# A change to a kernel

A Trainium2 kernel in Tile. Each change is traced through the code before it is run; then its result is given, and at the end why.

## The reference

~~~python
import numpy as np
from scipy.special import erf
def setup_inputs():
    batch, m, k, h, n = 16, 512, 768, 3072, 768
    return {
        "x": np.random.randn(batch, m, k).astype(np.float32),
        "w1": np.random.randn(k, h).astype(np.float32),
        "b1": np.random.randn(h).astype(np.float32),
        "w2": np.random.randn(h, n).astype(np.float32),
    }
def reference(x: np.ndarray, w1: np.ndarray, b1: np.ndarray,
              w2: np.ndarray) -> np.ndarray:
    y = np.matmul(x, w1) + b1
    y = 0.5 * y * (1.0 + erf(y / np.sqrt(2.0)))
    return np.matmul(y, w2).astype(np.float32)
import numpy as _np_drawn
_drawn = setup_inputs
def setup_inputs():
    _np_drawn.random.seed(137043012)
    return _drawn()
~~~

## The kernel

This version passes the check below.

~~~python
from contextlib import ExitStack
import concourse.bass as bass
import concourse.tile as tile
from concourse import bass_utils, mybir
from concourse._compat import with_exitstack
from concourse.masks import make_identity
FP32 = mybir.dt.float32
F16 = mybir.dt.float16
P = 128
ADD = mybir.AluOpType.add
SUB = mybir.AluOpType.subtract
GELU = mybir.ActivationFunctionType.Gelu
PSUM = bass.MemoryType.PSUM
B11, B21, T1, B22, T3, T2, T4 = range(7)
RAW = {B11: (0, 0), T1: (0, 1), B21: (1, 0), B22: (1, 1)}
@with_exitstack
def kernel_body(
    ctx: ExitStack,
    tc: tile.TileContext,
    x: bass.AP,
    w1: bass.AP,
    b1: bass.AP,
    w2: bass.AP,
    out: bass.AP,
):
    nc = tc.nc
    B, M, K = x.shape
    H = w1.shape[1]
    N = w2.shape[1]
    R = B * M
    SB = 1024
    RH = SB // 2
    nsb = R // SB
    KQ = K // P // 2
    NH = H // P // 2
    N2 = N // 2
    NU = RH // P
    xr = x.rearrange("b (s p) k -> p (b s) k", p=P)
    orr = out.rearrange("b (s p) n -> p (b s) n", p=P)
    w1r = w1.rearrange("(kc p) c -> p kc c", p=P)
    w2r = w2.rearrange("(hc s p) n -> p s hc n", s=2, p=P)
    NQ = NH // 2
    N4 = N2 // 2
    FQ = 2 * N4
    wp = ctx.enter_context(tc.tile_pool(name="wp", bufs=1))
    pp = ctx.enter_context(tc.tile_pool(name="pp", bufs=1, space=PSUM))
    dp = ctx.enter_context(tc.tile_pool(name="dp", bufs=1, space=bass.MemoryType.DRAM))
    w1s = [dp.tile([P, 7 * KQ * P], F16, name=f"w1s{n}") for n in range(NH)]
    w2s = {(p, q): dp.tile([P, NQ, N4], F16, name=f"w2s{p}{q}")
           for p in range(1, 8) for q in range(1, 8)}
    ONE = 2
    WB = NQ * N4
    SBUFS = NH * RH
    LB = NQ * 2 * P
    RING = 10
    PAR = 2 * RH * N2 // P
    GR = 4 * NH * RH
    XT_N, XS_N = 4 * KQ * RH, 3 * KQ * RH
    WT_N = 7 * KQ * P
    W2_N = 2 * NH * N4
    GS_N = NH * P
    o_pw = 2 * GR
    o_wt = o_pw + 3 * 1024
    o_tmp = o_wt + 3 * WT_N
    o_x0 = o_tmp + 8 * RH
    o_x1 = o_x0 + W2_N + 2 * GS_N + W2_N
    o_w2 = o_x1 + XT_N + XS_N
    o_ring = o_wt + 2 * WT_N
    o_sum = o_ring + RING * WB
    o_lev = o_sum + 2 * SBUFS
    o_par = o_lev + 8 * LB
    assert XT_N + XS_N <= o_x1 - o_x0 and 2 * GS_N + PAR <= XT_N and W2_N <= XS_N
    assert 2 * XT_N + XS_N + 2 * WT_N + 3 * K <= GR
    arena = wp.tile([P, max(o_w2 + 4 * W2_N, o_par + 4 * PAR)], F16, name="arena")
    def cut(off, n, pattern=None, **dims):
        ap = arena[:, off:off + n]
        return ap.rearrange(pattern, **dims) if pattern else ap
    def halves(off):
        return [cut(off + h * (GR // 2), GR // 2, "p (c a r) -> p c a r", c=NH, a=2)
                for h in range(2)]
    Gs = [halves(0), halves(GR)]
    def g_of(sb):
        return Gs[min(sb, 1)]
    def xt_at(off):
        return cut(off, XT_N, "p (a c r) -> p a c r", a=2, c=2 * KQ)
    def xs_at(off):
        return [cut(off + k * (XS_N // 3), XS_N // 3, "p (c r) -> p c r", c=KQ)
                for k in range(3)]
    XTs = {0: xt_at(o_x0), 1: xt_at(o_x1)}
    XSs = {0: xs_at(o_x0 + XT_N), 1: xs_at(o_x1 + XT_N)}
    for sb in range(2, nsb):
        XTs[sb] = xt_at(sb % 2 * XT_N)
        XSs[sb] = xs_at(2 * XT_N)
    def wt_at(off):
        return cut(off, WT_N)
    def w1_raw(wt):
        return wt[:, 0:4 * KQ * P].rearrange("p (k c) -> p k c", c=2 * P)
    def w1_op(wt, slot):
        raw = wt[:, 0:4 * KQ * P].rearrange("p (a k b c) -> p a b k c", a=2, k=KQ, b=2)
        if slot in RAW:
            return raw[:, RAW[slot][0], RAW[slot][1]]
        return wt[:, slot * KQ * P:(slot + 1) * KQ * P].rearrange("p (k c) -> p k c", c=P)
    o_wt2 = 2 * XT_N + XS_N
    wt_own = [wt_at(o_wt + k * WT_N) for k in range(3)]
    W2P = 2 * W2_N
    o_far = [o_w2 + W2P, o_w2 + W2P + WT_N, o_w2 + W2P + 2 * WT_N, o_w2 + W2P - WT_N]
    slots = dict(enumerate([wt_at(o_wt + k * WT_N) for k in range(3)] + [wt_at(o) for o in o_far]))
    slots.update({7: slots[0], 8: slots[1], 9: slots[2], 10: slots[3], 11: slots[4]})
    wt_late = [wt_at(o_wt2), wt_at(o_wt2 + WT_N)] + wt_own[:2]
    wt_far = [wt_at(o_lev + 8 * RH + k * WT_N) for k in range(3)]
    assert 8 * RH + 3 * WT_N <= 8 * LB
    xh_late = [cut(o_wt2 + 2 * WT_N + k * K, K) for k in range(3)]
    pws = [cut(o_pw + k * 1024, 1024).bitcast(FP32) for k in range(3)]
    ring = [cut(o_ring + k * WB, WB, "p (c n) -> p c n", c=NQ) for k in range(RING)]
    GA, GB = [cut(o_sum + k * SBUFS, SBUFS, "p (c r) -> p c r", c=NH) for k in range(2)]
    lev = [[cut(o_lev + (4 * b + k) * LB, LB, "p (c r) -> p c r", c=NQ) for k in range(4)]
           for b in range(2)]
    lev0 = [cut(o_par + PAR + k * LB, LB, "p (c r) -> p c r", c=NQ) for k in range(4)]
    par = [cut(o_par + k * PAR, PAR).bitcast(FP32).rearrange(
        "p (r t h n) -> p r t h n", r=2, t=2, h=2) for k in range(4)]
    def tmp_at(off):
        return cut(off, 4 * RH).bitcast(FP32).rearrange("p (a r) -> p a r", a=2)
    tmps = [tmp_at(o_par + 3 * k * PAR) for k in range(2)]
    tmps0 = [tmp_at(o_lev + 4 * k * RH) for k in range(2)]
    tmps1 = [tmp_at(o_tmp + 4 * k * RH) for k in range(2)]
    o_stage = o_wt + PAR
    stage = [cut(o_stage + k * WB, WB, "p (c n) -> p c n", c=NQ)
             for k in range((o_x0 - o_stage) // WB)]
    w2rows = [cut(o_w2 + k * W2P, W2P, "p (c n) -> p c n", c=NH) for k in range(2)]
    w2v = {}
    for k, pair in enumerate(((B11, T3), (B21, B22))):
        for m, slot in enumerate(pair):
            w2v[slot] = w2rows[k][:, :, m * N2:(m + 1) * N2].rearrange("p c (h n) -> p h c n", h=2)
    for slot, off in ((T2, o_x0), (T1, o_x0 + W2_N + 2 * GS_N), (T4, o_x1 + XT_N)):
        w2v[slot] = cut(off, W2_N, "p (h c n) -> p h c n", h=2, c=NH)
    GS = [cut(o, GS_N, "p (c r) -> p c r", c=NH)
          for o in (o_x0 + W2_N, o_x0 + W2_N + GS_N, o_x1, o_x1 + GS_N)]
    osbs = [[cut(o + a * 2 * N, 2 * N).bitcast(FP32) for a in range(2)]
            for o in (o_wt, o_x1 + 2 * GS_N)]
    par02, par04, par1, par4 = [cut(o, PAR).bitcast(FP32).rearrange(
        "p (r t h n) -> p r t h n", r=2, t=2, h=2)
        for o in (o_wt, o_x1, 2 * XT_N, o_x1 + 2 * GS_N)]
    par11 = cut(o_w2, W2P).bitcast(FP32).rearrange("p (c n) -> p c n", c=NH)[:, 0:8, 0:N4].rearrange(
        "p (r t h) n -> p r t h n", r=2, t=2)
    osbs1 = [[cut(XT_N + 6 * N + k % 2 * 2 * N2, 2 * N2).bitcast(FP32),
              cut(XT_N + k % 3 * 2 * N, 2 * N).bitcast(FP32)] for k in range(NU)]
    def strip(h, a, c, r):
        return Gs[0][h][:, c:c + NQ, a, r:r + 2 * P]
    def wb_at(off):
        return cut(off, WB, "p (c n) -> p c n", c=NQ)
    S = [strip(0, a, c, r) for r in (0, 2 * P) for c in (0, NQ) for a in range(2)]
    hyb_lev = [[S[0], S[1], Gs[0][1][:, 0:NQ, 0, 2 * P:RH], S[2]],
               [S[3], S[4], Gs[0][1][:, 0:NQ, 1, 2 * P:RH], S[6]],
               [S[5], S[7], S[0], S[1]],
               [S[2], S[3], S[4], S[6]],
               [S[5], S[0], S[7], S[2]]]
    spare = stage + [wb_at(2 * XT_N + o) for o in
                     (PAR, PAR + WB, XT_N, XT_N + WB)]
    xh_mid = [cut(2 * XT_N + XT_N + 2 * WB + k * K, K) for k in (2, 3, 4, 0, 1)]
    assert XT_N + 2 * WB + 5 * K == GR // 2
    w4 = {7: stage[6], 5: stage[4], 6: stage[5], 4: wb_at(o_x0 + W2_N)}
    hyb_w = [{7: stage[3], 5: stage[0], 6: stage[1], 4: stage[2]}, w4, w4,
             {7: stage[0], 5: stage[1], 6: stage[2], 4: stage[3]},
             {7: stage[6], 5: stage[4], 6: stage[5], 4: stage[1]}]
    b1t = wp.tile([P, 2 * NH], FP32, name="b1t")
    ident = wp.tile([P, P], F16, name="ident")
    bX = [pp.tile([P, 512], FP32, name=f"bX{k}") for k in range(2)]
    bY = [pp.tile([P, 512], FP32, name=f"bY{k}") for k in range(2)]
    bZ = pp.tile([P, 512], FP32, name="bZ")
    bW = pp.tile([P, 512], FP32, name="bW")
    bT = [pp.tile([P, 2 * KQ, P], F16, name=f"bT{k}") for k in range(2)]
    with tc.manual_schedule():
        soon, queue, late, slow = [], [], [], []
        def tt(o, a, b, op):
            nc.vector.tensor_tensor(out=o, in0=a, in1=b, op=op)
        def later(n, f, q=None):
            (queue if q is None else q).append((70 + n * 0.52, f))
        def sums(ns):
            for q in (soon, queue):
                while q and ns >= q[0][0] * 0.6:
                    ns -= q[0][0]
                    q.pop(0)[1]()
        def flush(q):
            while q:
                q.pop(0)[1]()
        wts = {}
        def hi_of(n):
            sb, k = divmod(n, NH)
            return k if sb < ONE else k // 2 + NQ * (k % 2)
        def load_wt(n):
            hi = hi_of(n)
            if n >= NH:
                sb, k = divmod(n, NH)
                wts[n] = wt_far[k - 4] if 4 <= k < 7 else wt_late[(sb + 2 + k - 7 * (k > 6)) % 4]
                nc.sync.dma_start(out=wts[n], in_=w1s[hi][:])
                return
            wts[n] = slots[n]
            nc.gpsimd.dma_start(out=w1_raw(wts[n]), in_=w1r[:, :, 2 * hi * P:2 * (hi + 1) * P])
        def keep(n):
            nc.sync.dma_start(out=w1s[hi_of(n)][:], in_=wts[n])
        def prep_wt(n, ks=()):
            o = {s: w1_op(wts[n], s) for s in range(7)}
            early = ((T3, B22, T1, SUB), (T2, T3, B11, ADD), (T4, B21, T2, SUB), (T1, T1, B11, SUB))
            usual = ((T3, B22, T1, SUB), (T1, T1, B11, SUB), (T2, B22, T1, SUB), (T4, B21, T2, SUB))
            for d, a, b, op in [early[k] for k in ks] if ks else usual:
                later(KQ * P, lambda d=d, a=a, b=b, op=op: tt(o[d], o[a], o[b], op), soon)
        def load_w2(k, c0, c1):
            nc.gpsimd.dma_start(out=w2rows[k][:, c0:c1, :], in_=w2r[:, k, c0:c1, :])
        W2C = 3
        def prep_w2(d, c, q):
            a, b = {T1: (T3, B11), T2: (B22, T1), T3: (B22, T3), T4: (B21, T2)}[d]
            o = [w2v[s][:, :, c:c + W2C, :] for s in (d, a, b)]
            later(2 * W2C * N4, lambda: tt(*o, SUB), q)
        SLOT = {1: B11, 2: B21, 3: B22, 4: T4, 5: T1, 6: T2, 7: T3}
        puts, raws, LAG = [], [], [2]
        def quarters(p):
            w = w2v[SLOT[p]]
            return w[:, 0, 0:NQ, :], w[:, 1, 0:NQ, :], w[:, 0, NQ:NH, :], w[:, 1, NQ:NH, :]
        def split_w2(p, t, q=None, ns=(7, 5, 6, 4)):
            b11, b12, b21, b22 = quarters(p)
            def put(q, src, eng=nc.sync):
                eng.dma_start(out=w2s[p, q][:], in_=src)
            t = {n: spare[k] for n, k in zip((7, 5, 6, 4), t)}
            for n, a, b in ((7, b22, b12), (5, b12, b11), (6, b22, t[5]), (4, b21, t[6])):
                def f(n=n, a=a, b=b):
                    tt(t[n], a, b, SUB)
                    puts.append([LAG[0], lambda eng: put(n, t[n], eng)])
                if n in ns:
                    later(WB, f, slow if q is None else q)
        def load_w2s(m, qs):
            for q in qs:
                nc.sync.dma_start(out=hyb_w[m][q], in_=w2s[HYBRID[m][1], q][:])
        def raw_w2(p):
            b11, _, b21, b22 = quarters(p)
            for n, b in ((1, b11), (2, b21), (3, b22)):
                raws.append(lambda p=p, n=n, b=b: nc.sync.dma_start(out=w2s[p, n][:], in_=b))
        ORDER = (1, 6, 2, 7, 5, 4, 3)
        w2_order = [(ORDER[0], q) for q in (1, 2, 5, 6)]
        for i in range(1, 8):
            for d, q in ((0, 1), (1, 7), (0, 5), (1, 3), (0, 6), (1, 4), (0, 2)):
                if 0 <= i - d < 7:
                    w2_order.append((ORDER[i - d], q))
        w2_at = {pq: n for n, pq in enumerate(w2_order)}
        def ring_of(sb, n):
            return ring[((sb - ONE) * 49 + n) % RING]
        def load_ring(sb, n):
            if n < 49 and sb < nsb:
                nc.sync.dma_start(out=ring_of(sb, n), in_=w2s[w2_order[n]][:])
        xhs = {}
        def xh_of(sb, t):
            if sb < ONE:
                return cut(sb * GR + GR // 2 + t * K, K)
            return xh_mid[t % 5 if t < 5 else t - 5] if sb == ONE else xh_late[t % 3]
        def load_x(sb, t):
            xhs[t] = xh_of(sb, t)
            nc.gpsimd.dma_start(out=xhs[t], in_=xr[:, sb * 8 + t, :])
        def xT_of(sb, t):
            return XTs[sb][:, t // NU, :, (t % NU) * P:(t % NU + 1) * P]
        def transpose_dma(sb, t):
            nc.sync.dma_start_transpose(out=xT_of(sb, t), in_=xhs[t])
        def copy_halves(out, in_):
            for c in (slice(0, KQ), slice(KQ, 2 * KQ)):
                nc.scalar.copy(out=out[:, c, :], in_=in_[:, c, :])
        def transpose_pe(sb, t, copy=nc.scalar.copy):
            for kc in range(2 * KQ):
                nc.tensor.transpose(out=bT[t % 2][:, kc, :], in_=xhs[t][:, kc * P:(kc + 1) * P],
                                    identity=ident[:])
            copy(out=xT_of(sb, t), in_=bT[t % 2][:])
        def blocks(sb):
            XT = XTs[sb]
            return [XT[:, a, c:c + KQ, :] for a in range(2) for c in (0, KQ)]
        def x_sums(sb, q, r=slice(0, RH), ks=range(4)):
            A11, A12, A21, A22 = [a[:, :, r] for a in blocks(sb)]
            S1, S2, S4 = [a[:, :, r] for a in XSs[sb]]
            n = KQ * len(range(RH)[r])
            ops = ((S1, A21, A22, ADD), (S2, S1, A11, SUB), (A21, A11, A21, SUB), (S4, A12, S2, SUB))
            for k in ks:
                later(n, lambda k=k: tt(*ops[k]), q)
        def g_sum(k, U, c0=0, c1=NH, q=None):
            G1, G2 = g_of(U // NU)
            r = slice(U % NU * P, (U % NU + 1) * P)
            g11, g21 = G1[:, c0:c1, 0, r], G1[:, c0:c1, 1, r]
            g12, g22 = G2[:, c0:c1, 0, r], G2[:, c0:c1, 1, r]
            s = [t[:, c0:c1, :] for t in GS]
            a, b, op = ((g21, g22, ADD), (s[0], g11, SUB), (g11, g21, SUB), (g12, s[1], SUB))[k]
            later((c1 - c0) * P, lambda: tt(s[k], a, b, op), q)
        G1, G2 = Gs[1]
        OPERAND = {1: G1[:, :, 0, :], 2: G2[:, :, 0, :], 3: GB, 4: G2[:, :, 1, :],
                   5: GA, 6: GB, 7: G1[:, :, 1, :]}
        HYBRID = ((0, 2), (0, 4), (1, 4), (1, 1), (1, 2))
        def operand(sb, p):
            return OPERAND[p] if sb else Gs[0][1][:, :, p // 4, :]
        def half_sums(c, ks=(0, 1, 2)):
            g11, g21, g22 = G1[:, c, 0, :], G1[:, c, 1, :], G2[:, c, 1, :]
            n = len(range(NH)[c]) * RH
            for k in ks:
                o, a, b, op = ((GA[:, c, :], g21, g22, ADD), (GB[:, c, :], GA[:, c, :], g11, SUB),
                               (g21, g11, g21, SUB))[k]
                later(n, lambda o=o, a=a, b=b, op=op: tt(o, a, b, op))
        def s4_sum(r, h):
            c, rr = slice(h * NQ, (h + 1) * NQ), slice(r * 2 * P, (r + 1) * 2 * P)
            later(NQ * 2 * P, lambda: tt(GB[:, c, rr], G2[:, c, 0, rr], GB[:, c, rr], SUB))
        def lev_of(i):
            return lev[(i - 1) % 2] if i else lev0
        def lev_sums(i, c0=0, c1=NQ, ks=(0, 1, 2, 3), q=None, m=None):
            A = OPERAND[ORDER[i]] if m is None else operand(*HYBRID[m])
            levs = None if m is None else hyb_lev[m]
            a11, a12 = A[:, c0:c1, 0:2 * P], A[:, NQ + c0:NQ + c1, 0:2 * P]
            a21, a22 = A[:, c0:c1, 2 * P:RH], A[:, NQ + c0:NQ + c1, 2 * P:RH]
            s = [t[:, c0:c1, :] for t in (lev_of(i) if levs is None else levs)]
            for k in ks:
                a, b, op = ((a21, a22, ADD), (s[0], a11, SUB), (a11, a21, SUB),
                            (a12, s[1], SUB))[k]
                later((c1 - c0) * 2 * P, lambda k=k, a=a, b=b, op=op: tt(s[k], a, b, op), q)
        class Unit1:
            F = RH
            C = KQ
            def __init__(self, g, sb, k):
                self.g, self.sb, self.k = g, sb, k
                self.hi = hi_of(sb * NH + k)
                self.wt = wts[k if sb < ONE else sb * NH + k]
                self.G = g_of(sb)
                self.XS = XSs[sb]
            def mm(self, p, dst, first, c0, c1):
                A11, A12, A21, A22 = blocks(self.sb)
                a, slot = {1: (A11, B11), 2: (A12, B21), 3: (self.XS[2], B22), 4: (A22, T4),
                           5: (self.XS[0], T1), 6: (self.XS[1], T2), 7: (A21, T3)}[p]
                for c in range(c0, c1):
                    nc.tensor.matmul(out=dst[:, 0:RH], lhsT=w1_op(self.wt, slot)[:, c, :],
                                     rhs=a[:, c, :], start=first and c == 0,
                                     stop=c == self.C - 1, skip_group_check=True)
            def alloc(self):
                self.tmp = (tmps1 if self.sb < ONE else
                            tmps0 if self.sb > ONE and self.k < 4 else tmps)[self.g % 2]
            def c12(self):
                return self.tmp[:, 0, :]
            def c22(self):
                return self.tmp[:, 1, :]
            def right_done(self):
                hi = self.hi
                nc.scalar.activation(out=self.G[1][:, hi, :, :], in_=self.tmp, func=GELU,
                                     bias=b1t[:, 2 * hi + 1:2 * hi + 2])
            def left_done(self, row, bank):
                hi = self.hi
                nc.scalar.activation(out=self.G[0][:, hi, row, :], in_=bank[:, 0:RH], func=GELU,
                                     bias=b1t[:, 2 * hi:2 * hi + 1])
        class Unit2:
            F = N2
            C = NH
            def __init__(self, g, sb, u):
                self.g, self.sb, self.u = g, sb, u
                self.lean = sb > 0
                self.o = osbs1[u - NU] if self.lean else osbs[u % 2]
            def mm(self, p, dst, first, c0, c1):
                if p in (2, 4) or self.lean and p == 1:
                    return
                r = slice(self.u * P, (self.u + 1) * P)
                G1, G2 = g_of(self.sb)
                w = w2v[SLOT[p]]
                for c in range(c0, c1):
                    a = {1: G1[:, c, 0, r], 3: GS[3][:, c, :], 5: GS[0][:, c, :], 6: GS[1][:, c, :],
                         7: GS[2][:, c, :]}[p]
                    nc.tensor.matmul(out=dst[:, 0:N2], lhsT=a, rhs=w[:, :, c, :],
                                     start=first and c == 0, stop=c == self.C - 1,
                                     skip_group_check=True)
            def alloc(self):
                pass
            def rows(self, o):
                return o[:, self.u // 2, self.u % 2].rearrange("p h n -> p (h n)")
            def c12(self):
                return self.o[0] if self.lean else self.o[0][:, N2:N]
            def c22(self):
                return self.o[1][:, N2:N]
            def right_done(self):
                nc.gpsimd.dma_start(out=orr[:, self.sb * 8 + self.u, N2:N], in_=self.o[0]) if self.lean else \
                    nc.sync.dma_start(out=orr[:, self.sb * 8 + self.u, :], in_=self.o[0])
            def left_done(self, row, bank):
                if self.lean and row == 0:
                    return
                if self.lean:
                    tt(self.o[1][:, 0:N2], bank[:, 0:N2], self.rows(par4), ADD)
                else:
                    nc.scalar.copy(out=self.o[row][:, 0:N2], in_=bank[:, 0:N2])
                if row == 1:
                    eng = nc.gpsimd if self.lean else nc.sync
                    eng.dma_start(out=orr[:, self.sb * 8 + NU + self.u, :], in_=self.o[1])
        units3 = {}
        class Unit3:
            F = FQ
            C = 2 * NQ
            def __init__(self, g, sb, i):
                self.g, self.sb, self.i = g, sb, i
                self.p = ORDER[i]
                units3[self.p] = self
                add, dst = {1: (None, 0), 6: (0, 1), 2: (0, 0), 7: (1, 2), 5: (None, 3),
                            3: (1, 1), 4: (2, 0)}[self.p]
                self.add = None if add is None else par[add]
                self.dst = par[dst]
                self.alloc = lambda: None
            def mm(self, q, dst, first, c0, c1, ts=(0, 1)):
                A = OPERAND[self.p]
                s = lev_of(self.i)
                n = w2_at[self.p, q]
                w = ring_of(self.sb, n)
                for c in range(NQ):
                    for t in ts:
                        r = slice(t * P, (t + 1) * P)
                        rr = slice((2 + t) * P, (3 + t) * P)
                        a = {1: A[:, c, r], 2: A[:, NQ + c, r], 4: A[:, NQ + c, rr],
                             3: s[3][:, c, r], 5: s[0][:, c, r], 6: s[1][:, c, r],
                             7: s[2][:, c, r]}[q]
                        nc.tensor.matmul(out=dst[:, t * N4:(t + 1) * N4], lhsT=a,
                                         rhs=w[:, c, :],
                                         start=first and c == 0 and t == ts[0],
                                         stop=c == NQ - 1, skip_group_check=True)
                load_ring(self.sb, n + RING)
            def last(self, banks):
                for t in range(2):
                    self.mm(4, banks[t], True, 0, self.C, (t,))
                    o = self.dst[:, 1, t, 0, :]
                    tt(o, banks[t][:, t * N4:(t + 1) * N4], o, ADD)
                    (nc.sync, nc.scalar)[t].dma_start(out=orr[:, self.sb * 8 + 2 + t, N2:N2 + N4], in_=o)
            def quarter(self, o, r, h):
                return o[:, r, :, h, :]
            def bank(self, b):
                return b[:, 0:FQ].rearrange("p (t n) -> p t n", t=2)
            def c12(self):
                return self.quarter(self.dst, 0, 1)
            def c22(self):
                return self.quarter(self.dst, 1, 1)
            def right_done(self):
                pass
            def store(self, r):
                bottom, right = {2: (0, 0), 3: (0, 1), 4: (1, 0), 5: (1, 1)}[self.p]
                s0 = self.sb * 8 + bottom * NU + 2 * r
                eng = nc.sync if self.sb + 1 == nsb and self.p != 2 else nc.gpsimd
                eng.dma_start(out=orr[:, s0:s0 + 2, right * N2:(right + 1) * N2],
                              in_=self.dst[:, r].rearrange("p t h n -> p t (h n)"))
            def store_quarter(self, r, h):
                s0 = self.sb * 8 + 2 * r
                c0 = N2 + h * N4
                nc.sync.dma_start(out=orr[:, s0:s0 + 2, c0:c0 + N4], in_=self.dst[:, r, :, h, :])
            @property
            def ends(self):
                return self.sb + 1 == nsb and self.p == ORDER[-1]
            def left_done(self, row, bank):
                o = self.quarter(self.dst, row, 0)
                if self.add is None:
                    nc.scalar.copy(out=o, in_=self.bank(bank))
                else:
                    nc.vector.tensor_tensor(out=o, in0=self.bank(bank),
                                            in1=self.quarter(self.add, row, 0), op=ADD)
                if row == 1:
                    self.finish()
            def finish(self):
                if not self.ends and self.p in (2, 3, 4):
                    self.store(0)
                    self.store(1)
                if self.p == 5:
                    for r in range(2):
                        later(2 * N2, lambda r=r: tt(par[1][:, r], par[1][:, r], par[3][:, r],
                                                     ADD), soon)
            def c22_sum(self, r):
                tt(par[3][:, r], par[2][:, r], par[3][:, r], ADD)
                self.store(r)
        class UnitH(Unit3):
            def __init__(self, g, sb, m):
                self.g, (self.sb, self.p) = g, HYBRID[m]
                self.lev, self.w = hyb_lev[m], dict(hyb_w[m])
                b11, _, b21, b22 = quarters(self.p)
                self.w.update({1: b11, 2: b21, 3: b22})
                self.add = par1 if self.sb and self.p == 2 else None
                self.dst = {(0, 2): par02, (0, 4): par04, (1, 1): par1, (1, 4): par4,
                            (1, 2): par11}[self.sb, self.p]
                self.alloc = lambda: None
            def mm(self, q, dst, first, c0, c1):
                A, s = operand(self.sb, self.p), self.lev
                for c in range(NQ):
                    for t in range(2):
                        r = slice(t * P, (t + 1) * P)
                        rr = slice((2 + t) * P, (3 + t) * P)
                        a = {1: A[:, c, r], 2: A[:, NQ + c, r], 4: A[:, NQ + c, rr],
                             3: s[3][:, c, r], 5: s[0][:, c, r], 6: s[1][:, c, r],
                             7: s[2][:, c, r]}[q]
                        nc.tensor.matmul(out=dst[:, t * N4:(t + 1) * N4], lhsT=a,
                                         rhs=self.w[q][:, c, :],
                                         start=first and c == 0 and t == 0,
                                         stop=c == NQ - 1, skip_group_check=True)
            def finish(self):
                if self.sb and self.p != 2:
                    return
                for n in range(NU):
                    o = orr[:, self.sb * 8 + self.p // 4 * NU + n, 0:N2].rearrange(
                        "p (h n) -> p h n", h=2)
                    d = self.dst[:, n // 2, n % 2]
                    if self.sb:
                        nc.gpsimd.dma_start(out=o, in_=d)
                    else:
                        nc.gpsimd.dma_start(out=o, in_=d, accum_op=ADD)
        def p1(u, c0, c1):
            u.mm(1, bX[u.g % 2], True, c0, c1)
        def copy_xy(u):
            if isinstance(u, Unit2) and u.lean:
                nc.scalar.copy(out=bY[u.g % 2][:, 0:u.F], in_=u.rows(par1))
                return
            nc.scalar.copy(out=bY[u.g % 2][:, 0:u.F], in_=bX[u.g % 2][:, 0:u.F])
        def add_c22(u):
            w = u.pw[0]
            if isinstance(u, Unit3):
                nc.vector.tensor_tensor(out=u.c22(), in0=u.bank(bY[u.g % 2]), in1=u.bank(w), op=ADD)
            else:
                nc.vector.tensor_tensor(out=u.c22(), in0=bY[u.g % 2][:, 0:u.F],
                                        in1=w[:, 0:u.F], op=ADD)
        def p7(u):
            u.mm(7, bY[u.g % 2], False, 0, u.C)
            add_c22(u)
            if isinstance(u, Unit3) and u.ends:
                u.store_quarter(1, 1)
                u.left_done(1, bY[u.g % 2])
        def p5(u):
            u.mm(5, bW, True, 0, u.C)
            w = pws[u.g % 2]
            nc.scalar.copy(out=w[:, 0:u.F], in_=bW[:, 0:u.F])
            u.pw = [w, w]
            if isinstance(u, Unit3) and u.add is not None:
                u.pw[0] = pws[2]
                nc.vector.tensor_tensor(out=u.bank(u.pw[0]), in0=u.bank(bW),
                                        in1=u.quarter(u.add, 1, 1), op=ADD)
        def p3(u):
            u.mm(3, bZ, False, 0, u.C)
            w = u.pw[1]
            if isinstance(u, Unit3):
                nc.vector.tensor_tensor(out=u.c12(), in0=u.bank(bZ), in1=u.bank(w), op=ADD)
                if u.ends:
                    u.store(0)
            else:
                nc.vector.tensor_tensor(out=u.c12(), in0=bZ[:, 0:u.F], in1=w[:, 0:u.F], op=ADD)
        def p4(u):
            if isinstance(u, Unit3) and u.ends:
                u.last(bX)
                return
            u.mm(4, bY[u.g % 2], False, 0, u.C)
            u.left_done(1, bY[u.g % 2])
        def p6(u):
            u.mm(6, bY[u.g % 2], False, 0, u.C)
            on_act = isinstance(u, Unit3) or isinstance(u, Unit2) or (isinstance(u, Unit1) and u.sb >= ONE and u.g % 2)
            if isinstance(u, Unit3) and u.add is not None:
                nc.vector.tensor_tensor(out=u.bank(bZ), in0=u.bank(bY[u.g % 2]),
                                        in1=u.quarter(u.add, 0, 1), op=ADD)
            elif on_act:
                nc.scalar.copy(out=bZ[:, 0:u.F], in_=bY[u.g % 2][:, 0:u.F])
            else:
                nc.vector.tensor_copy(out=bZ[:, 0:u.F], in_=bY[u.g % 2][:, 0:u.F])
        def p2(u):
            u.mm(2, bX[u.g % 2], False, 0, u.C)
            u.alloc()
            u.left_done(0, bX[u.g % 2])
        def period(i, j, fill):
            if isinstance(j, Unit1) and isinstance(i, Unit3):
                p1(i, 0, i.C)
                copy_xy(i)
                p7(j)
                fill(1)
                p3(j)
                j.right_done()
                p2(i)
                fill(2)
                p5(i)
                fill(3)
                p4(j)
                fill(4)
                p6(i)
                fill(5)
                fill(6)
                return
            if i:
                p1(i, 0, i.C)
                copy_xy(i)
            lean = isinstance(j, Unit2) and j.lean and isinstance(i, Unit2)
            if lean:
                p5(i)
            if j:
                p7(j)
            fill(1)
            if i and not lean:
                p5(i)
            fill(2)
            if j:
                p3(j)
            fill(3)
            if i:
                p6(i)
            if j:
                j.right_done()
            fill(4)
            if j:
                p4(j)
            fill(5)
            if i:
                p2(i)
            fill(6)
        xf = cut(GR, 8 * K).bitcast(FP32).rearrange("p (t k) -> p t k", t=4)
        wf = cut(GR + 8 * K, 8 * KQ * P).bitcast(FP32).rearrange("p (k c) -> p k c", c=2 * P)
        bf = cut(GR + 8 * K + 8 * KQ * P, 2 * P).bitcast(FP32)[0:2 * NH, :]
        idf = cut(GR + 8 * K + 8 * KQ * P + 2 * P, 2 * P).bitcast(FP32)
        assert 8 * K + 8 * KQ * P + 4 * P <= GR // 2
        for t in range(4):
            nc.sync.dma_start(out=xf[:, t, :], in_=xr[:, t, :])
        wts[0] = slots[0]
        for half in range(2):
            r = slice(half * KQ, (half + 1) * KQ)
            nc.sync.dma_start(out=wf[:, r, :], in_=w1r[:, r, 0:2 * P])
        nc.scalar.dma_start(out=bf, in_=b1.rearrange("(hc p) -> hc p", p=P))
        zero = XTs[1][:, 0]
        nc.vector.memset(zero[:, 0, :], 0.0)
        nc.scalar.activation(out=zero[:, 1, 0:1], in_=zero[:, 0, 0:1], func=GELU)
        make_identity(nc, ident[:])
        make_identity(nc, idf)
        nc.gpsimd.tensor_copy(out=xh_of(0, 4)[:, 0:1], in_=xf[:, 0, 0:1])
        load_wt(1)
        for t in range(4, 8):
            load_x(0, t)
        for n in range(2, 4):
            load_wt(n)
        def spin(n):
            for k in range(n):
                nc.tensor.matmul(out=(bX[1], bY[1])[k % 2][:], lhsT=zero[:, 0, 0:P], rhs=zero[:, 0, :],
                                 start=True, stop=True, skip_group_check=True)
        spin(9)
        for t in range(4):
            xhs[t] = xh_of(0, t)
            nc.vector.tensor_copy(out=xhs[t], in_=xf[:, t, :])
            transpose_pe(0, t, copy_halves if t == 3 else nc.scalar.copy)
            if t == 0:
                nc.tensor.transpose(out=bW[:, 0:2 * NH], in_=bf, identity=idf[0:2 * NH, 0:2 * NH])
                nc.scalar.copy(out=b1t[:], in_=bW[:, 0:2 * NH])
            spin(2)
        for r, c in ((slice(0, KQ), slice(0, P)), (slice(0, KQ), slice(P, 2 * P)),
                     (slice(KQ, 2 * KQ), slice(0, 2 * P))):
            nc.vector.tensor_copy(out=w1_raw(wts[0])[:, r, c], in_=wf[:, r, c])
        banks = {(0, 0): (bX[0], bY[0]), (1, 0): (bX[1], bY[1]),
                 (0, 1): (bW, bZ), (1, 1): (bX[1], bY[1])}
        def plain(n, row, side, half, r=slice(0, RH)):
            slot = ((B11, T1), (B21, B22))[half][side]
            for c in range(KQ):
                nc.tensor.matmul(out=banks[n, row][side][:, r], lhsT=w1_op(wts[n], slot)[:, c, :],
                                 rhs=blocks(0)[2 * row + half][:, c, r],
                                 start=half == 0 and c == 0 and r.start == 0,
                                 stop=half == 1 and c == KQ - 1, skip_group_check=True)
        def plain_done(n, row, side):
            nc.scalar.activation(out=Gs[0][side][:, n, row, :], in_=banks[n, row][side][:, 0:RH],
                                 func=GELU, bias=b1t[:, 2 * n + side:2 * n + side + 1])
        top, bottom = slice(0, 2 * P), slice(2 * P, RH)
        prep_wt(0, range(3))
        flush(soon)
        for half in range(2):
            for side in range(2):
                plain(0, 0, side, half)
        for side in range(2):
            plain_done(0, 0, side)
        prep_wt(1, range(3))
        flush(soon)
        plain(1, 0, 0, 0)
        transpose_pe(0, 4)
        plain(1, 0, 0, 1)
        plain_done(1, 0, 0)
        transpose_pe(0, 5, nc.vector.tensor_copy)
        plain(1, 0, 1, 0)
        transpose_pe(0, 6)
        plain(1, 0, 1, 1)
        plain_done(1, 0, 1)
        plain(0, 1, 0, 0, top)
        plain(0, 1, 1, 0, top)
        transpose_pe(0, 7, nc.vector.tensor_copy)
        plain(0, 1, 0, 1, top)
        plain(0, 1, 1, 1, top)
        for side in range(2):
            for half in range(2):
                plain(1, 1, side, half, top)
        x_sums(0, soon, top, (0, 1))
        x_sums(0, soon, bottom, (0, 1))
        flush(soon)
        for side in range(2):
            for half in range(2):
                plain(0, 1, side, half, bottom)
            plain_done(0, 1, side)
        plain(1, 1, 0, 0, bottom)
        plain(1, 1, 0, 1, bottom)
        plain_done(1, 1, 0)
        plain(1, 1, 1, 0, bottom)
        prep_wt(2)
        last = [soon.pop()]
        for k in (2, 3):
            for r in (top, bottom):
                x_sums(0, soon, r, (k,))
        flush(soon)
        soon += last
        seq = ([(0, k) for k in range(7)] +
               [(1, 0), (1, 1), (1, 2), (0, 7), (1, 3), (0, 8), (1, 4), (0, 9), (1, 6), (0, 10), (0, 11),
                (1, 5), (1, 10), (1, 11), (1, 7), (1, 8), (1, 9)])
        at = {u: n for n, u in enumerate(seq)}
        over = {7: 0, 8: 1, 9: 2, 10: 3, 11: 4}
        def load_next_x(sb, ts):
            for t in ts:
                load_x(sb, t)
        w2_at_pos = {8: (0, 0, 2), 9: (0, 2, 4), 11: (0, 4, 6), 13: (0, 6, 8),
                     at[1, 6] + 1: (0, 8, 10), at[1, 6] + 2: (0, 10, 12),
                     at[1, 5] + 1: (1, 7, 12), at[1, 10] + 1: (1, 0, 3), at[1, 11] + 1: (1, 3, 7)}
        def loads_a(pos):
            if pos == 0:
                load_wt(4)
                load_next_x(1, (0, 4, 1, 5))
                load_wt(5)
                load_next_x(1, (2, 6, 3, 7))
                load_wt(6)
            for n in range(7, NH):
                if pos == at[1, over[n]] + 1:
                    load_wt(n)
            if pos in w2_at_pos:
                load_w2(*w2_at_pos[pos])
        X1_PE = (3, 7)
        X1_AT = ((5, 2), (6, 1))
        KEEP = {at[1, 0]: range(7), at[0, 7] + 1: (7,), at[0, 8]: (8,), at[0, 9]: (9,), at[0, 10]: (10,), at[0, 11]: (11,)}
        def transposes_a(pos):
            for t in (pos - 1, pos + 3):
                if t not in X1_PE:
                    transpose_dma(1, t)
        def fill_a(pos, slot):
            if pos == 2 and slot == 1:
                plain(1, 1, 1, 1, bottom)
                plain_done(1, 1, 1)
            if (pos, slot) in X1_AT:
                transpose_pe(1, X1_PE[X1_AT.index((pos, slot))])
            if pos == at[1, 0] - 1 and slot == 2:
                x_sums(1, soon, slice(RH // 2, RH), (0, 1))
            if slot == (1 if pos < at[1, 0] else 4) and pos + 1 < len(seq) and seq[pos + 1][0] == 0:
                prep_wt(seq[pos + 1][1])
            if slot == 4:
                if pos in (3, 4):
                    prep_wt(pos - 3, (3,))
                for m, c in ((21, 9), (22, 0), (23, 3), (23, 6)):
                    if pos == m:
                        prep_w2(T2, c, queue)
                        prep_w2(T3, c, late if m == 23 else queue)
                if pos == 23:
                    for c in range(0, NH, W2C):
                        prep_w2(T4, c, late)
            if slot == 1:
                if pos == at[1, 0] - 2:
                    x_sums(1, soon, slice(0, RH // 2), (0, 1))
                if pos == at[1, 0]:
                    x_sums(1, soon, ks=(2, 3))
                if pos == at[0, NH - 1] + 2:
                    for c in range(0, NH, W2C):
                        prep_w2(T1, c, queue)
                    for k in (0, 1):
                        g_sum(k, 0)
            if pos > at[0, NH - 1]:
                if slot in (1, 4):
                    sums((0, 1100, 0, 0, 1500)[slot])
            elif slot in (1, 2, 4, 5):
                sums((0, 600, 300, 0, 600, 300)[slot])
            if slot == 5:
                loads_a(pos)
                if pos < 5:
                    transposes_a(pos)
                for n in KEEP.get(pos, ()):
                    keep(n)
            if slot == 6:
                flush(soon)
        def fill_mm1(sb, k, slot):
            n = sb * NH + k
            if sb > ONE and k in (0, 1) and slot == 2:
                units3[5].c22_sum(k)
            if slot == 1:
                if k in (6, 10):
                    lev_sums(0, *((0, 3) if k == 6 else (3, 5)), q=soon)
                elif k >= 3 and k % 2 == 1:
                    m = (k - 3) // 2
                    half_sums(slice(m, m + NQ + 1, NQ), (0, 1, 2) if m < 4 else (0, 1))
                    if k == 9:
                        lev_sums(1, 0, 3)
                        lev_sums(2, 0, 3)
                sums(500)
            if slot == 4:
                sums(1500)
            if slot == 5:
                sums(500)
            if slot == 3 and sb + 1 < nsb:
                if 1 <= k < 9:
                    load_x(sb + 1, k - 1)
                if 3 <= k < 11:
                    transpose_dma(sb + 1, k - 3)
            if slot == 5:
                for m in {0: (3, 4), 1: (5, 6, 7), 2: (8,), 3: (9,), 4: (10,), 8: (11,)}.get(k, ()):
                    if sb * NH + m not in wts:
                        load_wt(sb * NH + m)
                if k >= 3:
                    for m in range(2 * (k - 3), min(2 * (k - 2), RING)):
                        load_ring(sb, m)
            if slot == 6:
                flush(soon)
        def drain(slot, n=0, eng=nc.sync, wait=True):
            for f in puts:
                f[0] -= 1
            while puts and not (wait and puts[0][0] > 0):
                puts.pop(0)[1](eng)
            for f in raws[:n]:
                f()
            del raws[:n]
        def fill_mm2_one(sb, U, slot):
            if slot == 1:
                flush(queue)
                g_sum(2, U, q=soon)
                if U == 0:
                    g_sum(3, U, q=soon)
                flush(soon)
                if U == 0:
                    for p in (1, 2, 3, 5, 6, 7, 4):
                        raw_w2(p)
                    w4 = (6, 4, 5, 3)
                    split_w2(4, w4, ns=(5, 6, 4))
                    split_w2(1, (0, 1, 2, 6))
                    split_w2(2, (3, 0, 1, 2))
                    split_w2(4, w4, ns=(7,))
            drain(slot, 2 if U == 0 and slot > 1 else 0)
            if slot == 2:
                soon.extend(late)
                late.clear()
                if U + 1 < NU:
                    g_sum(0, U + 1, q=soon)
            if slot == 3 and U > 0:
                g_sum(3, U, q=soon)
            if slot == 4 and U + 1 < NU:
                g_sum(1, U + 1, q=soon)
            if U + 2 == NU and slot == 5:
                lev_sums(None, m=0, ks=(0, 1, 3))
            if U + 1 == NU and slot == 4:
                lev_sums(None, m=0, ks=(2,))
            if slot > 1:
                sums(1200)
            if slow and (U and slot > 1 or slot > 4):
                slow.pop(0)[1]()
                if slow and slot == 6:
                    slow.pop(0)[1]()
            if slot == 6 and U + 1 == NU:
                flush(slow)
                flush(queue)
        def fill_hyb(sb, m, slot):
            drain(slot, int(slot > 1))
            if m == 0 and slot == 1:
                load_w2s(1, (4,))
                lev_sums(None, m=1)
            if m == 0 and slot == 6:
                lev_sums(None, m=2)
            if m == 2 and slot == 1:
                load_w2s(3, (5, 6, 7, 4))
                lev_sums(None, m=3, ks=(0, 1, 2))
            if m == 2 and slot == 4:
                lev_sums(None, m=3, ks=(3,))
            if m == 3 and slot == 1:
                load_w2s(4, (5, 6, 7))
                lev_sums(None, m=4, ks=(0, 1, 2))
            if m == 3 and slot == 4:
                lev_sums(None, m=4, ks=(3,))
            if m == 4 and slot == 1:
                load_w2s(4, (4,))
            if m == 2 and slot == 5:
                for p in (6, 7):
                    split_w2(p, (7, 8, 9, 10))
            if slow and (m == 2 or slot in (1, 4, 6)):
                slow.pop(0)[1]()
            if m == 4 and slot == 2:
                for k in (0, 1):
                    g_sum(k, NU)
            if slot > 0:
                sums(1200)
            if slot == 6:
                flush(queue)
                if m == 2:
                    load_next_x(2, range(5))
                if m == 4:
                    for t in range(3):
                        transpose_dma(2, t)
                    load_next_x(2, range(5, 8))
                    for t in range(3, 5):
                        transpose_dma(2, t)
        def fill_lean(sb, k, slot):
            U = NU + k
            drain(slot)
            if slot == 1:
                flush(queue)
                g_sum(2, U, q=soon)
                flush(soon)
            if slot == 2 and k + 1 < NU:
                g_sum(0, U + 1, q=soon)
            if slot == 3:
                g_sum(3, U, q=soon)
            if slot == 4 and k + 1 < NU:
                g_sum(1, U + 1, q=soon)
            if k == 0 and slot == 4:
                LAG[0] = 3
                for p in (5, 3):
                    split_w2(p, (0, 2, 3, 5))
            if slot > 1:
                sums(1200)
            if slow and slot in (2, 5):
                slow.pop(0)[1]()
            if k == 1 and slot == 2:
                for n in range(2):
                    load_wt(2 * NH + n)
            if k == 0 and slot == 6:
                for t in range(5, 8):
                    transpose_dma(2, t)
            if k == 3 and slot == 3:
                x_sums(2, soon)
            if k == 3 and slot == 5:
                for n in (2, 3):
                    load_wt(2 * NH + n)
            if slot == 6 and k == NU - 1:
                flush(soon)
                flush(queue)
                flush(slow)
                drain(slot, wait=False)
        def fill_mm2_two(sb, k, slot):
            if k == 0:
                if slot == 1:
                    lev_sums(0, NQ - 1, NQ, (0, 1), soon)
                    flush(soon)
                    lev_sums(0, NQ - 1, NQ, (2, 3), soon)
                    half_sums(slice(NQ - 1, NQ), (0, 1))
                    lev_sums(1, 3, NQ - 1)
                if slot == 6:
                    flush(queue)
                    half_sums(slice(NH - 1, NH), (0, 1))
                    lev_sums(1, NQ - 1, NQ)
                    flush(queue)
                    lev_sums(2, 3, NQ)
                    for m in (NQ - 2, NQ - 1):
                        half_sums(slice(m, m + NQ + 1, NQ), (2,))
            elif slot == 1:
                if k in (2, 3, 4, 5):
                    lev_sums(k + 1)
                if k == 4:
                    s4_sum(1, 1)
                    s4_sum(0, 1)
            if k == 1 and slot == 4:
                s4_sum(1, 0)
                s4_sum(0, 0)
            if k == 1 and slot < 4:
                sums(300)
            elif k > 0 or slot > 1:
                sums(1200)
            if slot == 6 and k > 0:
                flush(queue)
            if k == 6:
                if slot == 1:
                    flush(soon)
                if sb + 1 == nsb and slot in (1, 2):
                    units3[5].c22_sum(slot - 1)
            if sb + 1 < nsb:
                if k in (0, 5, 6) and slot == 6:
                    load_wt((sb + 1) * NH + max(k - 4, 0))
                if k == 6 and slot == 1:
                    x_sums(sb + 1, queue)
        units = [(Unit1, sb, k) for sb, k in seq]
        units += [(Unit2, 0, k) for k in range(NU)]
        units += [(UnitH, 1, m) for m in range(len(HYBRID))]
        units += [(Unit2, 1, k) for k in range(NU)]
        for sb in range(ONE, nsb):
            units += [(Unit1, sb, k) for k in range(NH)]
            units += [(Unit3, sb, k) for k in range(7)]
        prev = None
        for g, (kind, sb, k) in enumerate(units):
            if g < 2:
                loads_a(g)
                if g:
                    transposes_a(g)
                continue
            cur = kind(g, sb, k)
            if g < len(seq):
                period(cur, prev, lambda slot: fill_a(g, slot))
            else:
                f = {Unit1: fill_mm1, Unit2: fill_lean if sb else fill_mm2_one, UnitH: fill_hyb,
                     Unit3: fill_mm2_two}[kind]
                period(cur, prev, lambda slot: f(sb, k, slot))
            prev = cur
        period(None, prev, lambda slot: None)
_INS = ['x', 'w1', 'b1', 'w2']
_OUTS = [((16, 512, 768), 'float32')]
def kernel(**inputs):
    import numpy as _np
    import concourse.bacc as _bacc
    import concourse.tile as _tile
    from concourse import mybir as _mybir
    from concourse.bass_utils import run_bass_kernel_spmd as _run
    nc = _bacc.Bacc("TRN2", target_bir_lowering=False, num_devices=1)
    arrays, args = {}, []
    for name in _INS:
        a = _np.ascontiguousarray(inputs[name])
        if a.dtype.kind in "iu":
            a = a.astype(_np.int64)
        arrays[f"in_{name}_dram"] = a
        args.append(nc.dram_tensor(f"in_{name}_dram", a.shape, _mybir.dt.from_np(a.dtype), kind="ExternalInput").ap())
    for i, (shape, dtype) in enumerate(_OUTS):
        dt = _mybir.dt.from_np(_np.dtype(dtype))
        args.append(nc.dram_tensor(f"out_{i}_dram", shape, dt, kind="ExternalOutput").ap())
    with _tile.TileContext(nc) as tc:
        kernel_body(tc, *args)
    r = _run(nc, [arrays], core_ids=[0])
    got = tuple(r.results[0][f"out_{i}_dram"] for i in range(len(_OUTS)))
    return got[0]
~~~

## The check

Each version is built for the chip and then run in the instruction-level simulator with its race detector on. The run must end, and the outputs must be finite and agree with the reference within bounds. A version can fail by a data race, a semaphore race, a deadlock, NaN or inf, wrong values, a read of memory that it has not written, or a refusal by the build. The simulator fills memory that was never written with NaN and refuses most reads of bytes that still belong to an earlier tile. Tile gives a tile its slot at its first write; tiles of one tag take their slots in the order in which the code first writes them, while other ready work may be reordered; a deadlock over slots is found when the kernel is built. The race detector takes semaphore waits and drains, with what follows from them, as order. Queue order serves between TensorE's matmuls and transposes, except in the row-tile case below; on another engine it does not order a compute instruction's write after an earlier compute instruction's read, whatever the distance. It also counts as data races, when nothing orders them, two engines on one PSUM bank and 32-partition quadrant, reads included; two matmuls from different row tiles of one tiling mode into one bank and quadrant; and two Pool instructions in which different Q7 cores both read or both write the same 16 partitions, the cores being counted from each operand's start partition. A wait on an engine's compute instruction covers its earlier compute instructions. Most reads of SBUF or PSUM bytes last written under another tensor's name are refused, padding included.

## Change 1, to the kernel above

~~~diff
--- before.py
+++ after.py
@@ -159,9 +159,9 @@
     xh_mid = [cut(2 * XT_N + XT_N + 2 * WB + k * K, K) for k in (2, 3, 4, 0, 1)]
     assert XT_N + 2 * WB + 5 * K == GR // 2
     w4 = {7: stage[6], 5: stage[4], 6: stage[5], 4: wb_at(o_x0 + W2_N)}
-    hyb_w = [{7: stage[3], 5: stage[0], 6: stage[1], 4: stage[2]}, w4, w4,
-             {7: stage[0], 5: stage[1], 6: stage[2], 4: stage[3]},
-             {7: stage[6], 5: stage[4], 6: stage[5], 4: stage[1]}]
+    w2 = {7: stage[3], 5: stage[0], 6: stage[1], 4: stage[2]}
+    w1 = {7: wb_at(o_x0 + W2_N + WB), 5: wb_at(o_wt), 6: wb_at(o_wt + WB), 4: stage[6]}
+    hyb_w = [w2, w4, w4, w1, w2]
     b1t = wp.tile([P, 2 * NH], FP32, name="b1t")
     ident = wp.tile([P, P], F16, name="ident")
     bX = [pp.tile([P, 512], FP32, name=f"bX{k}") for k in range(2)]
@@ -823,7 +823,7 @@
                     split_w2(1, (0, 1, 2, 6))
                     split_w2(2, (3, 0, 1, 2))
                     split_w2(4, w4, ns=(7,))
-            drain(slot, 2 if U == 0 and slot > 1 else 0)
+            drain(slot, 3 if U == 0 and slot > 1 else int(U + 1 == NU))
             if slot == 2:
                 soon.extend(late)
                 late.clear()
@@ -847,27 +847,29 @@
                 flush(slow)
                 flush(queue)
         def fill_hyb(sb, m, slot):
-            drain(slot, int(slot > 1))
+            drain(slot)
             if m == 0 and slot == 1:
                 load_w2s(1, (4,))
                 lev_sums(None, m=1)
             if m == 0 and slot == 6:
                 lev_sums(None, m=2)
+            if m == 1 and slot == 1:
+                load_w2s(3, (7,))
             if m == 2 and slot == 1:
-                load_w2s(3, (5, 6, 7, 4))
                 lev_sums(None, m=3, ks=(0, 1, 2))
+            if m == 2 and slot == 3:
+                load_w2s(3, (4,))
+            if m == 2 and slot == 6:
+                load_w2s(3, (5, 6))
             if m == 2 and slot == 4:
                 lev_sums(None, m=3, ks=(3,))
             if m == 3 and slot == 1:
-                load_w2s(4, (5, 6, 7))
                 lev_sums(None, m=4, ks=(0, 1, 2))
             if m == 3 and slot == 4:
                 lev_sums(None, m=4, ks=(3,))
-            if m == 4 and slot == 1:
-                load_w2s(4, (4,))
             if m == 2 and slot == 5:
-                for p in (6, 7):
-                    split_w2(p, (7, 8, 9, 10))
+                split_w2(6, (7, 8, 9, 10))
+                split_w2(7, (4, 5, 7, 8))
             if slow and (m == 2 or slot in (1, 4, 6)):
                 slow.pop(0)[1]()
             if m == 4 and slot == 2:
@@ -900,8 +902,8 @@
                 g_sum(1, U + 1, q=soon)
             if k == 0 and slot == 4:
                 LAG[0] = 3
-                for p in (5, 3):
-                    split_w2(p, (0, 2, 3, 5))
+                split_w2(5, (6, 3, 2, 0))
+                split_w2(3, (1, 4, 5, 9))
             if slot > 1:
                 sums(1200)
             if slow and slot in (2, 5):
~~~

### Trace

1. Hunks, in order.
 - `hyb_w`: new names `w2` and `w1`. m=0 and m=4 share `stage[3,0,1,2]`. m=3 moves to two blocks at `o_wt`, one at `o_x0 + W2_N + WB`, and `stage[6]`.
 - `fill_mm2_one`: raw stores drain 3 per slot at U=0 and 1 per slot at U=3.
 - `fill_hyb`: raw drains are removed. Loads for m=3 go to (m1, slot 1), (m2, slot 3) and (m2, slot 6), and the loads for m=4 are removed. `split_w2(7, ...)` gets places (4, 5, 7, 8).
 - `fill_lean`: `split_w2(5)` gets (6, 3, 2, 0) and `split_w2(3)` gets (1, 4, 5, 9).

2. Names. Do the dicts `w1` and `w2` hide the input APs from a later use? `H = w1.shape[1]`, `w1r` and `w2r` are all formed earlier, and later code uses only `w1r` and `w2r`. `wb_at` is defined before `hyb_w`. This closes.

3. Layout, in F16 elements. WB=6·192=1152, PAR=3072, GR=24576, XT_N=6144, XS_N=4608, WT_N=2688.
 - o_pw=49152, o_wt=52224, o_tmp=60288, o_x0=64384, o_stage=55296.
 - The number of stages is (64384−55296)//1152 = 7, so `stage[k]` starts at 55296+1152k and `stage[6]` is 62208..63360.
 - `spare[7]`=15360, `spare[8]`=16512, `spare[9]`=2·XT_N+XT_N=18432..19584, `spare[10]`=19584.

 All of these are cuts of one `arena`, so no tile changes and the total does not grow.

4. Raw stores. The list holds 7·3=21 entries, filled at U=0 slot 1. Slots 2 to 6 of U=0 take 15, and the six slots of U=3 take `int(U + 1 == NU)`=1 each, giving 21. Are the sources final?
 - The first 15 cover p=1,2,3,5,6, that is B11, B21, B22, T1, T2.
 - T1 and T2 are put in `queue` and issued at the latest by `flush(queue)` at U=0 slot 1.
 - T3 in part and T4 pass through `late`, then `soon`, and are issued by U=0 slot 4. Their stores come at U=3.

 This closes: nothing is left for the removed `int(slot > 1)` drains.

5. m=0 and m=4 through `w2`. `split_w2(2, (3, 0, 1, 2))` puts q=7,5,6,4 in stage 3,0,1,2, after p=1's blocks there. Does anything overwrite stages 0 to 3 before m=4's last use? m=3 no longer loads there, and the splits of p=6 and p=7 use stages 4 and 5 and spares 7 to 10. m=4's q=7 and q=4 run in the next period (lean k=0): `p7(j)` before `fill(1)`, then `p4(j)` between `fill(4)` and `fill(5)`. The first lean split, queued at k=0 slot 4, pops at slot 5 and goes to `stage[6]`. This closes.

6. m=3's q=5 and q=6 at 52224..54528 lie inside `par02`, the result of m=0. `finish` of m=0 runs from `p4(j)` in period m=1, which issues the accumulating stores. The loads come at m2 slot 6, later in the code; Tile tracks that write after read. `p5` and `p6` of m=3 run in period m=3. Closes.

7. m=3's q=7 at 70144..71296 overlaps GS[0] and GS[1]. Their last reads for sb=0 are `p5` and `p6` of U=3. The load is at m1 slot 1. The next writes are `g_sum` at m4 slot 2, and m=3's `p7` comes before `fill(1)` of period m=4. Closes.

8. m=3's q=4 goes to `stage[6]`, loaded by `if m == 2 and slot == 3: load_w2s(3, (4,))`. `w4 = {7: stage[6], ...}` serves both m=1 and m=2. When does m=2 read its q=7?
 - `period(i, j, fill)` runs `p1, p5, p6, p2` for the current unit and `p7, p3, p4` for the previous one.
 - Period m=2 runs `p7(j)` for m=1, so m=1 has read stage 6 by then. `fill(3)` of that period then writes w2s[1,4] into stage 6.
 - Period m=3 runs `p7(j)` with j = m=2, whose `self.w[7]` is stage 6. It now holds block (1,4), not (4,7).

 Could this path be skipped? `UnitH` subclasses `Unit3`, and the early branch needs j to be `Unit1`, so the general branch runs. Nothing reloads (4,7): `load_w2s(1, (4,))` loads only q=4. Semaphores from Tile order the DMA before that matmul, so the wrong operand is read on every run. For sb=1, p=4, the product q=7 goes through `u.mm(7, bY...)` into `c22` and then `left_done`, so `par4` is wrong in its bottom quarters. `par4` is added into the output by the lean units. The data are finite.

9. Splits of p=6 and p=7. The eight closures pop at m2 slots 5, 6; m3 slots 1, 4, 6; m4 slots 1, 4, 6. p=7 therefore writes stage 4 at m3 slot 6, stage 5 at m4 slot 1, spare 7 at m4 slot 4 and spare 8 at m4 slot 6. m=2's q=5 and q=6 in stages 4 and 5 were used in period m=2. p=6's put from spare 7 goes out two drains after m2 slot 5, and that from spare 8 soon after, both before reuse. Closes.

10. Lean splits. p=5 then p=3 are queued at k=0 slot 4. Pops come at k0 s5; k1 s2, s5; k2 s2, s5; k3 s2, s5, which is seven. The eighth, p=3 q=4, runs in the flush at k3 slot 6 and writes `spare[9]`, 18432..19584. Who owns those bytes then? At k=1 slot 2, `load_wt(24)` fills `wt_late[(2+2+0)%4]` = `wt_late[0]` at o_wt2=12288+4608=16896, that is 16896..19584. The offset 18432−16896=1536 is 4·384, so slots 4, 5, 6 (T3, T2, T4) of that w1 block are replaced by w2 differences. `fill_mm1` loads only what is `not in wts`, so no reload occurs. Unit1 (sb=2, k=0) then reads them in `p6`, `p7` and `p4`. This is a second certain value fault.

11. Other lean places. Stage 0 (5, q=4) is put at k2 s5 and stage 1 (3, q=7) at k3 s2, both before `load_wt(27)` covers 54912..57600 at k3 s5. These close.

12. Weighing. DRAM reads are of written blocks, Tile orders the overlaps in the one arena, and the DMA shapes are unchanged. No build refusal, unwritten read or race shows in these lines. Two faults are certain. Step 8 comes first: block (1,4) stands in for (4,7) over half the rows of one super-block's partial result. Step 10 then damages a w1 block for sb=2. Both feed finite numbers of ordinary size into the outputs, with errors as large as the terms themselves. The forecast is a run that ends with wrong values.

Verdict before the run: it gives wrong values (chance of passing: 3 in 100).

### Result

The version gave wrong values.

~~~text
output 0 (16, 512, 768): relative error 3.538e-01 (under 2e-2 is asked for); farthest at (3, 493, 115): -8177.59716796875 for -63.05255126953125
~~~

## Trying a fix

Step 8's overwrite of `stage[6]` damages `par4`, which reaches output rows of the kind the message names, (3, 493, 115); step 10's `spare[9]` overwrite of `wt_late[0]` adds faults for sb=2. The 3.538e-01 covers both. Supply a later load and a free split place.

~~~diff
--- before.py
+++ after.py
@@ -858,5 +858,5 @@
             if m == 2 and slot == 1:
                 lev_sums(None, m=3, ks=(0, 1, 2))
-            if m == 2 and slot == 3:
+            if m == 3 and slot == 1:
                 load_w2s(3, (4,))
             if m == 2 and slot == 6:
@@ -904,5 +904,5 @@
                 LAG[0] = 3
                 split_w2(5, (6, 3, 2, 0))
-                split_w2(3, (1, 4, 5, 9))
+                split_w2(3, (1, 4, 5, 6))
             if slot > 1:
                 sums(1200)
~~~

At m=3 slot 1 the load follows `p7` of m=2, the last reader of `stage[6]`, and still precedes `p4` of m=3 in period m=4. The last lean split then uses `stage[6]`, whose block (5, 7) was put at k=1 slot 2; `load_wt(24)` and `load_wt(27)` do not touch it. Counts and totals stay the same. The remaining risk is a missed overlap among the other moved blocks; none was found in the recount. Chance of passing: 91 in 100.

The patched version passed the check.

The run confirms both edits together, not either one alone, and the patched version was not run on a chip. The patch cures: product 7 of m=2 now meets block (4,7), and the preloaded w1 block stays whole. The load of block (1,4) moves from m=2 slot 3 to m=3 slot 1, and the last lean difference from `spare[9]` to `stage[6]`; the rest of the change stays. No further place to mend shows.

## Why change 1 failed

Two rules from the code decide: `period` runs a unit's product 7 one period after its `p5`, `p6` and `p2`, and a preloaded block must stay untouched until its last read. Before the change, `stage[6]` was reloaded at m3 slot 1, after that `p7`, and the last lean difference went to `stage[5]`, outside the `wt_late` blocks. A chip would be harmed: the program itself names the wrong operand.

The trace in hindsight. Step 8 decided it: the reported element, row 1005 of super-block sb=1, lies in quarter (1,0) of `par4`, in the half that the step predicted. The deciding recounts of steps 3, 4 and 9 hold: `stage[6]` at 62208..63360, 15+6 = 21 raw stores, eight pops from m2 slot 5 to m4 slot 6. Step 10's fault follows from the code; the reported element, in sb=1, does not show it separately, and its own effect alone was not run. The patched version lacks it: the last difference goes to `stage[6]`, outside all four `wt_late` blocks.

To carry over. When a scratch block is reassigned in a kernel whose units finish some products one period late, list each product's actual read point: a new load goes after the last read of the block that it replaces and before the first read of its own. A difference that is flushed late must not fall between a preload of the same bytes and the last read of the preloaded block.
